# A change to a kernel

A Trainium2 kernel in raw Bass. Each change is traced through the code before it is run; then its result is given, and at the end why.

## The inputs

From the reference program:

~~~python
D_MODEL = 1024
BATCH = 1
SEQ = 1024
DEPTH = 2
N_MEM = 256
D_MAIN = D_MODEL
N_POOL_GROUPS = 4
POOL_WINDOWS = (2, 4, 8, 16)
POOL_GROUP = D_MAIN // N_POOL_GROUPS
FOX_HEADS = 16
FOX_HEAD_DIM = D_MAIN // FOX_HEADS
MEM_HEADS = 4
MEM_HEAD_DIM = 128
D_MEM = MEM_HEADS * MEM_HEAD_DIM
D_MIX = D_MAIN + D_MEM
D_IN = 2 * D_MIX
N_A = DEPTH // 2
N_B = DEPTH - N_A
Q_BLOCK = 128
ALPHA = (2 * DEPTH) ** 0.25
BETA = (8 * DEPTH) ** -0.25
LN_EPS = 1e-5
DEPTH_2 = 1
MIX_WIDTH = D_MODEL
GMLP_WIDTH = MIX_WIDTH // 2
RWKV_WIDTH = MIX_WIDTH - GMLP_WIDTH
HEAD_DIM = 64
GMLP_HEADS = GMLP_WIDTH // HEAD_DIM
RWKV_HEADS = RWKV_WIDTH // HEAD_DIM
CHUNK = 128
DECAY_LORA = 32
ICLR_LORA = 32
GATE_LORA = 96
RWKV_PROJ = 3 * RWKV_WIDTH + DECAY_LORA + ICLR_LORA + GATE_LORA
IN_WIDTH = 2 * GMLP_WIDTH + RWKV_PROJ
N_GROUPS = 4
EXPERTS_PER_GROUP = 8
N_EXPERTS = N_GROUPS * EXPERTS_PER_GROUP
TOP_K = 2
EXPERT_HIDDEN = 512
MOE_BLOCK = 128
RMS_EPS = 1e-6
GN_EPS = 64e-5
def setup_inputs(seed=0):
    out = dict(first_inputs(seed))
    for name, value in second_inputs(seed + 1).items():
        if name != "x":
            out[name + "_2"] = value
    return out
def setup_inputs(seed=0):
    import zlib
    import numpy as np
    out = dict(_drawn_inputs(seed))
    spreads = {}
    factors = {'mem': 2.888,
     'w_mem_kv': 2.747,
     'pool_scale': 3.359,
     'ada_b_2': 4.137,
     'norm1_g_2': 3.245,
     'gmlp_ln_w_2': 8.0,
     'gmlp_ln_b_2': 8.0,
     'gmlp_bs_2': 3.234,
     'rwkv_w2_2': 8.0,
     'rwkv_k_k_2': 21.809,
     'rwkv_k_a_2': 4.827,
     'rwkv_gn_w_2': 8.0,
     'rwkv_gn_b_2': 39.903,
     'norm2_g_2': 3.248,
     'router_group_b_2': 8.0,
     'router_expert_b_2': 25.15}
    for name, (base, spread) in spreads.items():
        noise = np.random.default_rng([zlib.crc32(name.encode()), seed]).standard_normal(out[name].shape)
        drawn = base * np.exp(spread * noise) if base else spread * noise
        out[name] = __import__('jax').numpy.asarray(drawn.astype(out[name].dtype))
    for name, factor in factors.items():
        out[name] = (out[name] * factor).astype(out[name].dtype)
    return out
~~~

## The kernel

This version passes the check below. Parts that the changes do not touch are left out, as marked.

~~~python
import math
from contextlib import ExitStack
import concourse.bass as bass
from concourse import mybir
F32 = mybir.dt.float32
F32R = mybir.dt.float32r
BF16 = mybir.dt.bfloat16
I32 = mybir.dt.int32
U32 = mybir.dt.uint32
ALU = mybir.AluOpType
ACT = mybir.ActivationFunctionType
X = mybir.AxisListType.X
P = 128
D = 1024
S = 1024
NT = S // P
ND = D // P
HALF = 512
NH = S // HALF
# ... lines 20 to 31 left out
PAD = 16
# ... lines 33 to 35 left out
class Ring:
    def __init__(self, banks, full, free):
        self.banks, self.full, self.free = banks, full, free
        self.n, self.at = 0, {}
    def take(self, key):
        self.at[key] = self.n
        self.n += 1
        before = self.n - len(self.banks)
        return self.banks[self.at[key] % len(self.banks)], (before if before > 0 else None)
    def next(self):
        before = self.n + 1 - len(self.banks)
        return self.banks[self.n % len(self.banks)], (before if before > 0 else None)
    def nth(self, key):
        return self.at[key] + 1
    def bank(self, key):
        return self.banks[self.at[key] % len(self.banks)]
class Chain:
    def __init__(self, sem):
        self.sem, self.n = sem, 0
# ... lines 55 to 62 left out
    def sem(self, name):
        if self.of_stage is None:
            return self.ctx.enter_context(self.nc.semaphore(name))
        self.of_stage.append(self.nc.alloc_semaphore(name=name))
        return self.of_stage[-1]
# ... lines 68 to 75 left out
def wait(eng, sem, value):
    if value is not None and value > 0:
        eng.wait_ge(sem, value)
def keep_warm(nc, E, pe, ring, n):
    bank, free = ring.next()
    wait(pe, ring.free, free)
    for _ in range(n):
        nc.tensor.matmul(bank[:, 0:P], E.ident[:], E.ident[:], start=True, stop=True)
class SplitX:
    def __init__(self, nc, E, name):
        self.nc, self.E = nc, E
# ... lines 87 to 91 left out
        E = self.E
# ... lines 93 to 95 left out
class SplitProducts:
    def __init__(self, nc, E, name, st, used):
        self.nc, self.E, self.used = nc, E, used
        self.slots = [E.sb(f"{name}_{i}", [P, ND, P], ctx=st) for i in range(2)]
        self.landed = [E.sem(f"{name}_landed{i}") for i in range(2)]
        self.hi, self.lo = ([E.sb(f"{name}_{x}{i}", [P, ND, P], F32R, ctx=st) for i in range(2)] for x in ("hi", "lo"))
# ... lines 102 to 116 left out
    def project(self, pe, bank, n, hf):
        E, cols = self.E, slice(hf * HALF, (hf + 1) * HALF)
        if n < self.ahead:
            hi, lo = E.w0_hi[n], E.w0_lo[n]
        else:
            pe.wait_ge(self.split, n - self.ahead + 1)
            hi, lo = self.hi[n % 2], self.lo[n % 2]
# ... lines 124 to 210 left out
def stage_memory_kv(nc, E, A):
    with ExitStack() as st:
# ... lines 213 to 215 left out
        with nc.Block() as block:
# ... lines 217 to 242 left out
            def _(sp):
                win = A["w_in"][0].rearrange("(c p) n -> p c n", p=P)
# ... lines 245 to 258 left out
class MemoryAttention:
    def __init__(self, nc, E, layer, ringA, ringD, st):
        self.nc, self.E, self.ringA, self.ringD = nc, E, ringA, ringD
# ... lines 262 to 280 left out
    def turn(self, pe, h):
        nc, ring = self.nc, self.ringA
        for tp in range(NT // 2):
            bank, free = ring.take(("t", h, tp))
            wait(pe, ring.free, free)
            pe.wait_ge(self.scaled, h * (NT // 2) + tp + 1)
            for m in range(NM):
                for j in range(2):
                    last = nc.tensor.transpose(bank[:, (2 * m + j) * P:(2 * m + j + 1) * P],
                                               self.probs[:, 2 * tp + j, m * P:(m + 1) * P], self.E.ident[:])
            last.then_inc(ring.full, 1)
    def values(self, pe, h):
        nc, ring = self.nc, self.ringD
        pe.wait_ge(self.ringA.free, self.ringA.nth(("t", h, NT // 2 - 1)))
        for hf in range(NH):
            bank, free = ring.take(("o", h, hf))
            wait(pe, ring.free, free)
# ... lines 298 to 321 left out
        for hf in range(NH):
# ... lines 323 to 336 left out
    def evacuate(self, act, h):
        nc, ring = self.nc, self.ringA
        for tp in range(NT // 2):
            act.wait_ge(ring.full, ring.nth(("t", h, tp)))
            if h > 0 and tp == 0:
                act.wait_ge(self.ringD.full, self.ringD.nth(("o", h - 1, NH - 1)))
            nc.scalar.copy(self.probsT[:, :, tp * 2 * P:(tp + 1) * 2 * P],
                           ring.bank(("t", h, tp)).rearrange("p (m n) -> p m n", m=NM)).then_inc(ring.free, 1)
def stage_layer0(nc, E, A):
    with ExitStack() as st:
# ... lines 347 to 352 left out
        edge = E.sb("edge", [P, PAD], ctx=st)
        ringA = Ring(E.banks[0:4], E.sem("l0A_full"), E.sem("l0A_free"))
        ringD = Ring(E.banks[4:8], E.sem("l0D_full"), E.sem("l0D_free"))
        pm_set = E.sem("pm_set")
        attn = MemoryAttention(nc, E, 0, ringA, ringD, st)
        win = A["w_in"][0].rearrange("(c p) n -> p c n", p=P)
# ... lines 359 to 365 left out
        def used(eng, n):
            kind, c, _ = order[n]
            ring = ringD if kind in "uq" else ringA
            eng.wait_ge(ring.full, ring.nth((kind, n // 6, c, NH - 1)))
# ... lines 370 to 382 left out
        with nc.Block() as block:
            @block.tensor
            def _(pe):
                def project(g):
                    for kind, c, col in order[6 * g:6 * g + 6]:
                        n = 6 * g + (("u", "u", "g", "g", "q", "m").index(kind) + (c if kind in "ug" else 0))
                        ring = ringD if kind in "uq" else ringA
                        for hf in range(NH):
                            bank, free = ring.take((kind, g, c, hf))
                            wait(pe, ring.free, free)
                            split.project(pe, bank, n, hf).then_inc(ring.full, 1)
                project(0)
                for g in range(G):
# ... lines 396 to 403 left out
                    for c in range(2):
                        for hf in range(NH):
                            bank, free = ringD.take(("mix", g, c, hf))
                            wait(pe, ringD.free, free)
# ... lines 408 to 412 left out
            def _(sp):
                for n, (kind, c, col) in enumerate(order):
                    if n >= split.ahead:
                        split.load(sp, n, win[:, :, col * P:(col + 1) * P])
                    if n % 6 == 1:
                        g = n // 6
                        if g > 1:
                            sp.wait_ge(ringD.full, ringD.nth(("mix", g - 2, 1, NH - 1)))
# ... lines 421 to 424 left out
                sp.wait_ge(ringD.full, ringD.nth(("o", G - 1, NH - 1)))
# ... lines 426 to 445 left out
            def _(dve):
# ... lines 447 to 451 left out
                def pool_mean(g, c):
# ... lines 453 to 459 left out
                    if g > 0 and c == 0:
                        dve.wait_ge(ringD.full, ringD.nth(("mix", g - 1, 1, NH - 1)))
# ... lines 462 to 465 left out
                    dve.sem_inc(pm_set, 1)
                evacuate_dve(dve, 0)
                for g in range(G):
                    attn.maxima(dve, link, g)
                    attn.normalise(dve, link, g)
                    dve.wait_ge(ringD.free, ringD.nth(("u", g, 1, NH - 1)))
# ... lines 472 to 475 left out
                    dve.wait_ge(ringA.free, ringA.nth(("m", g, 0, NH - 1)))
# ... lines 477 to 487 left out
class NormTurn:
    def __init__(self, nc, E, name, ring, st, rows_set, to, scale, shift):
        self.nc, self.E, self.ring, self.rows_set, self.to, self.scale, self.shift = nc, E, ring, rows_set, to, scale, shift
# ... lines 491 to 509 left out
    def turn(self, pe, t):
        nc, ring = self.nc, self.ring
        pe.wait_ge(self.xn_set, t + 1)
        for h in range(2):
            bank, free = ring.take(("t", t, h))
            wait(pe, ring.free, free)
            for c in range(4):
                last = nc.tensor.transpose(bank[:, c * P:(c + 1) * P], self.rows[t % 2][:, (4 * h + c) * P:(4 * h + c + 1) * P], self.E.ident[:])
            last.then_inc(ring.full, 1)
# ... lines 519 to 527 left out
def stage_out(nc, E, A, layer, rows_in, rows_out, modulate=False, whole=NY):
    n = f"{layer}"
    with ExitStack() as st:
        SPLIT = NY - whole
        if layer == 0:
# ... lines 533 to 551 left out
        ln_landed, x_hi_set, whole_used = E.sem("ln_landed" + n), E.sem("out_x_hi_set" + n), E.sem("whole_used" + n)
        var_set, dev_set, rows_set = E.sem("var_set" + n), E.sem("dev_set" + n), E.sem("rows_set" + n)
        ringD = Ring(E.banks[0:4], E.sem("outD_full" + n), E.sem("outD_free" + n))
        ringA = Ring(E.banks[4:8], E.sem("outA_full" + n), E.sem("outA_free" + n))
        norm = NormTurn(nc, E, "n1", ringA, st, rows_set, E.xT, E.mod[:, ND:2 * ND], E.mod[:, 0:ND]) if modulate else None
        with nc.Block() as block:
            @block.tensor
            def _(pe):
                def turn(t):
                    if modulate:
                        norm.turn(pe, t)
                        return
                    pe.wait_ge(rows_set, t + 1)
                    for h in range(2):
                        bank, free = ringA.take(("t", t, h))
                        wait(pe, ringA.free, free)
                        for c in range(4):
                            last = nc.tensor.transpose(bank[:, c * P:(c + 1) * P], xs[t % NX][:, (4 * h + c) * P:(4 * h + c + 1) * P], E.ident[:])
                        last.then_inc(ringA.full, 1)
                for t in range(NT):
                    banks = []
                    for hf in range(2):
                        bank, free = ringD.take(("y", t, hf))
                        wait(pe, ringD.free, free)
# ... lines 576 to 578 left out
                    for c, hf in by_chunk if t < NT - 1 else by_half:
                        first, final = c == 0, c == NY - 1
                        if t == 0 and layer == 0 and c < 2:
# ... lines 582 to 589 left out
                        if c < whole:
                            rows = E.wo_first[c][:, cols] if layer == 0 and c < 2 else wo[:, c, cols]
# ... lines 592 to 597 left out
                        if final:
                            last.then_inc(ringD.full, 1)
                        if layer == 1 and t == NT - 1 and c == whole - 1 and hf == 1:
# ... lines 601 to 609 stand in the diff
                    if t >= NX:
                        sp.wait_ge(stored[t % NX], 16 * (t // NX))
                        sp.wait_ge(ringA.full, ringA.nth(("t", t - NX, 1)))
                    sp.dma_start(xs[t % NX][:], rows_in[t * P:(t + 1) * P, :]).then_inc(x_landed[t % NX], 16)
                wv = A["w_out"][layer].rearrange("(c p) n -> p c n", p=P)
                for i in range(1, 6 if layer == 0 else 0):
                    sp.dma_start(wo[:, 2 * i:2 * i + 2, :], wv[:, 2 * i:2 * i + 2, :]).then_inc(wo_landed[i], 16)
                sp.dma_start(gain[:], A["ln_g"][layer:layer + 1, :].broadcast_to([P, D])).then_inc(ln_landed, 16)
# ... lines 618 to 624 stand in the diff
                        load_x(t - 1 + NX)
                if layer == 0:
# ... lines 627 to 636 stand in the diff
            def _(pool):
                for t in range(NT if SPLIT else 0):
                    cols = slice(t * P, (t + 1) * P)
# ... lines 640 to 646 left out
            def _(act):
# ... lines 648 to 651 left out
                def evacuate(t):
                    if modulate:
# ... lines 654 to 659 left out
                for t in range(NT):
                    act.wait_ge(var_set, t + 1)
                    nc.scalar.activation(dev[:], mv[:, 1:2], ACT.Sqrt, bias=E.eps_ln[:]).then_inc(dev_set, 1)
                    if modulate:
# ... lines 664 to 668 left out
            def _(dve):
# ... lines 670 to 681 left out
                for t in range(NT):
# ... lines 683 to 696 left out
                    if modulate:
# ... lines 698 to 700 left out
                if not modulate:
                    rest(NT - 1)
                E.chain_n = link.n
class Forget:
    def __init__(self, nc, E, A, ring, room, st):
        self.nc, self.E, self.A, self.ring = nc, E, A, ring
# ... lines 707 to 709 left out
        self.wf_lo, self.wf_hi = (E.sb("wf_" + x, [P, ND, FOX_HEADS], F32R, ctx=st) for x in ("lo", "hi"))
# ... lines 711 to 725 left out
        nc, E = self.nc, self.E
        pe.wait_ge(self.set["split"], 1)
        for hf in range(NH):
# ... lines 729 to 743 left out
    def biased(self, dve, link):
        V, ring, of = self.nc.vector, self.ring, self.set
        link(dve, V.memset(self.one, 1.0))
        for hf in range(NH):
# ... lines 748 to 750 left out
        dve.wait_ge(ring.free, ring.nth(("f", NH - 1)))
        V.tensor_scalar(self.low, self.z, 0.0, None, ALU.min).then_inc(of["logit"], 1)
    def sums(self, dve, link):
        V, of = self.nc.vector, self.set
# ... lines 755 to 758 left out
def stage_fox(nc, E, A):
# ... lines 760 to 762 left out
    with ExitStack() as st:
# ... lines 764 to 780 left out
        ringT = Ring(E.banks[4:6], E.sem("foxT_full"), E.sem("foxT_free"))
        ringP = Ring(E.banks[6:7], E.sem("foxP_full"), E.sem("foxP_free"))
# ... lines 783 to 785 left out
        win = A["w_in"][1].rearrange("(c p) n -> p c n", p=P)
# ... lines 787 to 823 left out
        with nc.Block() as block:
            @block.tensor
            def _(pe):
                def project(k, d0, d1):
                    kind, c, hf, m = pieces[k]
                    if d0 == 0:
                        bank, free = ringP.take((kind, c, hf))
                        wait(pe, ringP.free, free)
# ... lines 832 to 834 left out
                    hi, lo = w_hi[m % 2], w_lo[m % 2]
# ... lines 836 to 841 left out
                def scores(n):
                    c, i = n // NT, n % NT
                    wait(pe, score_free, 2 * n)
# ... lines 845 to 856 left out
                def turn(n, j):
                    pe.wait_ge(scaled, 2 * n + j + 1)
                    for s0, s1 in groups(n % NT):
                        bank, free = ringT.take(("t", n, j, s0))
                        wait(pe, ringT.free, free)
                        for s in range(s0, s1):
                            last = nc.tensor.transpose(bank[:, (s - s0) * P:(s - s0 + 1) * P], probs[j][:, s * P:(s + 1) * P], E.ident[:])
                        last.then_inc(ringT.full, 1)
                def turn_v(c, hf):
                    bank, free = ringT.take(("tv", c, hf))
                    wait(pe, ringT.free, free)
# ... lines 868 to 871 left out
                def values(c, g):
                    pe.wait_ge(ringT.free, ringT.nth(("tv", c, (2 * g + 1) // 4)))
                    wait(pe, y_free, c * 4 + g)
# ... lines 875 to 905 left out
            def _(sp):
                def load_w(m):
                    wait(sp, w_split, m - FIRST)
# ... lines 909 to 936 left out
            def _(act):
# ... lines 938 to 960 left out
                for n in range(STEPS + 1):
# ... lines 962 to 969 left out
                    if values_of(n):
                        c, g = values_of(n)
                        act.wait_ge(y_full, c * 4 + g + 1)
                        wait(act, y_free, c * 4 + g)
# ... lines 974 to 986 left out
            def _(dve):
# ... lines 988 to 1007 left out
                def turned_rest(n, j):
# ... lines 1009 to 1011 left out
                    for k, (s0, s1) in enumerate(groups(i)):
# ... lines 1013 to 1016 left out
                        dve.sem_inc(turned, 1)
# ... lines 1018 to 1022 left out
                for n in range(STEPS + 1):
# ... lines 1024 to 1036 left out
                    if v_half(n):
                        c, hf = v_half(n)
                        dve.wait_ge(v_hi_set, 2 * c + hf + 1)
                        tiles = v[:, 4 * hf:4 * hf + 4, :, :]
                        V.tensor_tensor(tiles[:, :, 1:3, :], ringT.bank(("tv", c, hf)).rearrange("p (t j n) -> p t j n", t=4, j=2),
                                        tiles[:, :, 0:4:3, :].bitcast(F32), ALU.subtract).then_inc(ringT.free, 1)
# ... lines 1043 to 1050 left out
def stage_memory_and_gates(nc, E, A, layer):
    n = f"{layer}"
    with ExitStack() as st:
        NW = 4
# ... lines 1055 to 1061 left out
        ringA = Ring(E.banks[0:4], E.sem("mA_full"), E.sem("mA_free"))
        ringD = Ring(E.banks[4:8], E.sem("mD_full"), E.sem("mD_free"))
# ... lines 1064 to 1074 left out
        win = A["w_in"][layer].rearrange("(c p) n -> p c n", p=P)
        def used(eng, m):
            kind, h = order[m]
            ring = ringD if kind == "q" else ringA
            eng.wait_ge(ring.full, ring.nth((kind, h) if kind in "kv" else (kind, h, NH - 1)))
        with nc.Block() as block:
            @block.tensor
            def _(pe):
                def memory(m):
# ... lines 1084 to 1086 left out
                    wait(pe, ringA.free, free)
# ... lines 1088 to 1095 left out
                def project(h):
                    for k, kind in enumerate("qm"):
                        m = KV + 2 * h + k
                        pe.wait_ge(w_split, m - KV + 1)
                        hi, lo = w_hi[m % 2], w_lo[m % NW]
                        ring = ringD if kind == "q" else ringA
                        for hf in range(NH):
                            cols = slice(hf * HALF, (hf + 1) * HALF)
                            bank, free = ring.take((kind, h, hf))
                            wait(pe, ring.free, free)
# ... lines 1106 to 1122 left out
                for h in range(MEM_HEADS):
                    pe.wait_ge(ringD.free, ringD.nth(("q", h, NH - 1)))
# ... lines 1125 to 1185 left out
            def _(act):
                def gate(h):
                    for hf in range(NH):
                        act.wait_ge(ringA.full, ringA.nth(("m", h, hf)))
                        nc.scalar.activation(E.yT[:, ND + h, hf * HALF:(hf + 1) * HALF], ringA.bank(("m", h, hf))[:], ACT.Silu).then_inc(ringA.free, 1)
                for m, (kind, h) in enumerate(order[0:KV]):
# ... lines 1192 to 1207 left out
            def _(dve):
                link = Chain(E.dve_chain)
                link.n = E.chain_n
                def queries(h):
                    for hf in range(NH):
# ... lines 1213 to 1229 left out
                for h in range(MEM_HEADS):
# ... lines 1231 to 1236 left out
                    dve.wait_ge(ringA.free, ringA.nth(("m", h, NH - 1)))
# ... lines 1238 to 1243 left out
GW = 512
RW = 512
HD = 64
NPAIR = RW // P
# ... lines 1248 to 1253 stand in the diff
UVW = 256
class Modulation:
    NG = 6 * D // HALF
# ... lines 1257 to 1261 left out
        self.nc, self.E, self.A, self.ring = nc, E, A, ring
# ... lines 1263 to 1273 left out
        A, gain = self.A, self.gain
        for to, src in ((self.c_cols[:], A["c_2_cols"]), (self.b[:], A["ada_b_2_cols"]),
                        (gain[:, 0:ND], A["norm1_g_2_cols"]), (gain[:, ND:2 * ND], A["norm2_g_2_cols"])):
# ... lines 1277 to 1279 left out
        for hf in range(2):
# ... lines 1281 to 1289 left out
        for hf in range(2):
# ... lines 1291 to 1297 left out
        V, to = self.nc.vector, self.sum[g % self.SUMS][:]
# ... lines 1299 to 1315 left out
    def total(self, pe, g):
        nc, E, part = self.nc, self.E, self.sum[g % self.SUMS]
        bank, free = self.ring.take(("ada", g))
        wait(pe, self.ring.free, free)
# ... lines 1320 to 1326 left out
    def take(self, dve, link, g):
        V, E, ring = self.nc.vector, self.E, self.ring
        dve.wait_ge(ring.full, ring.nth(("ada", g)))
        bank = ring.bank(("ada", g))
        if g in self.GATES:
            i, hf = self.GATES.index(g) // 2, g % 2
            dve.wait_ge(self.b_landed[hf], 16 * (i + 1))
            link(dve, V.tensor_tensor(self.rows[hf][:], bank[:], self.rows[hf][:], ALU.add))
            dve.sem_inc(ring.free, 1)
            dve.sem_inc(self.rows_set, 1)
        else:
            V.tensor_tensor(E.mod[:, 4 * g:4 * g + 4], bank[:, 0:4], self.b[:, 4 * g:4 * g + 4], ALU.add).then_inc(ring.free, 1)
    def gains(self, dve, link):
        V, E, ring = self.nc.vector, self.E, self.ring
# ... lines 1341 to 1344 left out
def stage_rwkv_pairs(nc, E, A):
    with ExitStack() as st:
        NW = 3
        w = [E.sb(f"wr_{i}", [P, ND, P], ctx=st) for i in range(NW)]
        w_landed = [E.sem(f"wr_landed{i}") for i in range(NW)]
        wl = E.w_lora
        wa2 = E.sb("wa2", [2 * LORA, RW], ctx=st)
        small = E.sem("rwkv_small")
# ... lines 1353 to 1359 stand in the diff
        blocksum = E.sb("blocksum", [P, P], ctx=st)
        restart = E.sb("restart", [P, S], ctx=st)
        E.sb("z_place", [P, 1 + S], ctx=st)
# ... lines 1363 to 1368 left out
        full = E.sb("m_full", [P, P], ctx=st)
# ... lines 1370 to 1375 left out
        abT, akT, rbT, rkT, Xm, XT, T1 = (E.sb(x, [P, 2, W], ctx=st) for x in ("abT", "akT", "rbT", "rkT", "Xm", "XT", "LX"))
        L = E.sb("L", [P, LEVELS, 2, W], ctx=st)
        aAV, GH = (E.sb(x, [P, 2, NT, 2 * HD], ctx=st) for x in ("aAV", "GH"))
# ... lines 1379 to 1386 stand in the diff
        mu_x_rest = [E.sb(f"mu_x_rest{i}", [n, 1], ctx=st) for i, (_, n) in enumerate(LORAS)]
        router_landed = E.sem("router_landed")
        modT, modT_set, mod_moved = E.sb("modT", [2 * ND, P], ctx=st), E.sem("modT_set"), E.sem("mod_rows_moved")
        uv_landed, uv_stored = E.sem("w_uv_landed"), [E.sem(f"uv_stored{i}") for i in range(2)]
        S_ = {x: E.sem("rw_" + x) for x in ("rest", "kept", "sq", "cc", "front", "level", "exp1", "exp2", "exp3", "stored", "tanh", "rstore", "ab")}
        w_in = A["w_in_2"][0].rearrange("(c p) n -> p c n", p=P)
        win = w_in[:, :, 2 * GW:]
# ... lines 1394 to 1400 left out
        units = [(q, t) for q in range(2 * GW // UVW) for t in range(NT)]
        assert sum(fill.values()) == len(units)
        script = [("lora",)]
# ... lines 1404 to 1410 left out
        for c in range(NPAIR):
            script.append(("turn", c))
# ... lines 1413 to 1424 left out
        with nc.Block() as block:
            @block.tensor
            def _(pe):
                def take(ring, key):
                    bank, free = ring.take(key)
                    wait(pe, ring.free, free)
                    return bank
# ... lines 1432 to 1440 stand in the diff
                                                        start=(d == 0), stop=(d == ND - 1))
                            last.then_inc(ringD.full, 1)
                def proj(c, kind):
                    m = 3 * c + KIND.index(kind)
                    pe.wait_ge(w_landed[m % NW], 16 * (m // NW + 1))
                    for hf in range(NH):
# ... lines 1447 to 1451 left out
                def small_(c):
                    pe.wait_ge(ringD.free, ringD.nth(("lora", 0, 1)))
                    pe.wait_ge(S_["tanh"], 1)
                    pe.wait_ge(small, 16 * E.n_small)
                    for hf in range(NH):
                        banks = [take(ringA, (name, c, hf)) for name in "wa"]
                        for bank, rows in zip(banks, (of_w, of_a)):
                            nc.tensor.matmul(bank[:], wa2[rows, c * P:(c + 1) * P], xwa[rows, hf * HALF:(hf + 1) * HALF],
                                             start=True, stop=True).then_inc(ringA.full, 1)
                def sums(c):
                    if c == 0:
                        pe.wait_ge(masks_set, E.n_masks)
                    pe.wait_ge(S_["sq"], c + 1)
                    for hf in range(NH):
                        bank = take(ringA, ("n", c, hf))
                        nc.tensor.matmul(bank[:], blocksum[:], tmp[:, hf * HALF:(hf + 1) * HALF], start=True, stop=True).then_inc(ringA.full, 1)
                def turn(c):
                    for x, src in (("v", v), ("k", k), ("b", bt), ("a", at)):
                        if x == "v":
                            pe.wait_ge(ringD.free, ringD.nth(("v", c, 1)))
                        if x == "k":
                            pe.wait_ge(S_["front"], c + 1)
                        for hf in range(NH):
                            bank = take(ringA, ("t" + x, c, hf))
                            for j in range(4):
                                t = 4 * hf + j
                                last = nc.tensor.transpose(bank[:, j * P:(j + 1) * P], src[:, t * P:(t + 1) * P], E.ident[:])
                            last.then_inc(ringA.full, 1)
                    bank = take(ringA, ("bonus", c))
                    for t in range(NT):
                        last = nc.tensor.matmul(bank[:, 2 * t:2 * t + 2], rate[:, t * P:(t + 1) * P], headsel[:], start=True, stop=True)
                    last.then_inc(ringA.full, 1)
# ... lines 1484 to 1507 left out
                def level(c, m):
                    for j in range(2):
                        pe.wait_ge(S_["level"], 2 * (LEVELS * c + m - 1) + j + 1)
# ... lines 1511 to 1526 left out
                def av(c):
                    pe.wait_ge(ringA.free, ringA.nth(("ta", c, NH - 1)))
# ... lines 1529 to 1588 left out
            def _(sp):
# ... lines 1590 to 1597 left out
                def load(m):
# ... lines 1599 to 1601 left out
                    sp.dma_start(w[m % NW][:], win[:, :, col:col + P]).then_inc(w_landed[m % NW], 16)
# ... lines 1603 to 1619 left out
                def turn(c):
                    sp.wait_ge(ringA.free, ringA.nth(("tv", c, 1)))
                    sp.dma_start(E.v_dram[:, :, c * P:(c + 1) * P], tok["v"][:]).then_inc(S_["rstore"], 16)
                    if c == 0:
                        sp.wait_ge(ringA.free, ringA.nth(("mod",)))
                        sp.dma_start(E.mod_dram.rearrange("i (k p) -> (i k) p", p=P), modT[:]).then_inc(mod_moved, 16)
# ... lines 1626 to 1628 left out
                def tail(c):
# ... lines 1630 to 1633 left out
                    for to, src in ((E.mt_dram, MTs), (E.n_dram, Ns), (E.qt_dram, QTs)):
                        sp.dma_start(to[:, c * S:(c + 1) * S], src).then_inc(S_["stored"], 16)
                    sp.dma_start(E.yi_dram[:, :, c * P:(c + 1) * P], Yi).then_inc(S_["stored"], 16)
# ... lines 1637 to 1648 left out
                def ahead(m):
                    if m == 1:
                        sp.wait_ge(S_["front"], NPAIR)
# ... lines 1652 to 1661 left out
                steps = {"proj": proj, "turn": turn, "A": a_part, "tail": tail, "fill": fill_}
# ... lines 1663 to 1667 left out
                sp.wait_ge(S_["stored"], 64 * NPAIR)
# ... lines 1669 to 1672 left out
                sp.wait_ge(S_["rstore"], 16 * NPAIR)
            @block.gpsimd
            def _(pool):
# ... lines 1676 to 1714 left out
                pool.sem_inc(masks_set, E.n_masks)
                for c in range(NPAIR):
                    for m in range(1, LEVELS + 1):
                        for j in range(2):
                            if m == 1:
                                pool.wait_ge(S_["ab"], 2 * c + j + 1)
                            if c > 0:
                                pool.wait_ge(ringA.full, ringA.nth(("T1", c - 1, m, j)))
                                if m == 2:
                                    pool.wait_ge(S_["stored"], 64 * c)
                            nc.gpsimd.tensor_tensor(L[:, m - 1, j, :].rearrange("p (t n) -> p t n", t=NT), abT[:, j, :].rearrange("p (t n) -> p t n", t=NT),
                                                    m_level[:, m:m + 1, :].broadcast_to([P, NT, C]), ALU.mult).then_inc(S_["level"], 1)
            @block.scalar
            def _(act):
                def got(key):
                    act.wait_ge(ringA.full, ringA.nth(key))
                    return ringA.bank(key)
                def lora():
                    nc.scalar.copy(modT[:], got(("mod",))[0:2 * ND, 0:P]).then_inc(ringA.free, 1)
                    act.wait_ge(S_["rest"], 1)
                    for i, (_, n) in enumerate(LORAS):
                        to = (xwa, E.xg)[i]
                        for hf in range(NH):
                            act.wait_ge(ringD.full, ringD.nth(("lora", i, hf)))
                            nc.scalar.activation(to[:, hf * HALF:(hf + 1) * HALF], ringD.bank(("lora", i, hf))[0:n, :], ACT.Copy,
                                                 scale=mu_x_rest[i][:]).then_inc(S_["kept"], 1)
                    act.wait_ge(ringD.free, ringD.nth(("lora", 0, 1)))
                    nc.scalar.activation(xwa[of_w, :], xwa[of_w, :], ACT.Tanh).then_inc(S_["tanh"], 1)
                    act.wait_ge(ringD.free, ringD.nth(("lora", 1, 1)))
                    nc.scalar.activation(E.xg[:], E.xg[:], ACT.Sigmoid)
                def proj(c, kind):
# ... lines 1746 to 1754 left out
                    for hf in range(NH):
                        act.wait_ge(ringD.full, ringD.nth((kind, c, hf)))
                        nc.scalar.activation(to[:, hf * HALF:(hf + 1) * HALF], ringD.bank((kind, c, hf))[:], ACT.Copy,
                                             scale=mu_rest[:, col:col + 1]).then_inc(S_["kept"], 1)
                def small_(c):
                    for hf in range(NH):
                        for name, to, bias in (("w", lw, w0c), ("a", rate, a0c)):
                            bank = got((name, c, hf))
                            if c > 0 and hf == 0:
                                if name == "w":
                                    act.wait_ge(S_["front"], c)
# ... lines 1766 to 1769 left out
                    if c > 0:
                        act.wait_ge(S_["front"], c)
                    nc.scalar.activation(tmp[:], k[:], ACT.Square, scale=kkc[:, c:c + 1]).then_inc(S_["sq"], 1)
                def sums(c):
                    for hf in range(NH):
# ... lines 1775 to 1778 left out
                    act.wait_ge(S_["cc"], c + 1)
                    nc.scalar.activation(e2[:], cl[:], ACT.Exp, scale=-1.0).then_inc(S_["exp1"], 1)
                    nc.scalar.activation(cl[:], cl[:], ACT.Exp).then_inc(S_["exp2"], 1)
                    nc.scalar.activation(E.carry[:, c, :], E.carry[:, c, :], ACT.Exp)
                    nc.scalar.activation(lw[:], lw[:], ACT.Exp).then_inc(S_["exp3"], 1)
                def turn(c):
                    for x in "vkba":
                        for hf in range(NH):
                            bank = got(("t" + x, c, hf))
                            if x == "v" and hf == 0 and c > 0:
                                act.wait_ge(S_["rstore"], 16 * c)
                            if x == "a":
                                if hf == 0 and c > 0:
                                    act.wait_ge(ringA.full, ringA.nth(("GH", c - 1, 1, 1)))
                                to = aAV[:, :, 4 * hf:4 * hf + 4, 0:HD].rearrange("p j t n -> p t j n")
                                nc.scalar.copy(to, bank.rearrange("p (t j n) -> p t j n", t=4, j=2)).then_inc(ringA.free, 1)
                            else:
                                nc.scalar.copy(tok[x][:, 4 * hf:4 * hf + 4, :], bank.rearrange("p (t n) -> p t n", t=4)).then_inc(ringA.free, 1)
                    bank = got(("bonus", c))
                    nc.scalar.copy(E.bonus[:, :, 2 * c:2 * c + 2], bank[:, 0:2 * NT].rearrange("p (t j) -> p t j", t=NT)).then_inc(ringA.free, 1)
# ... lines 1799 to 1807 left out
                def a_part(c):
                    if c > 0:
                        act.wait_ge(S_["level"], 2 * LEVELS * c)
                    for j in range(2):
# ... lines 1812 to 1814 left out
                        last.then_inc(S_["ab"], 1)
# ... lines 1816 to 1840 left out
                steps = {"lora": lora, "proj": proj, "small": small_, "sums": sums, "turn": turn, "A": a_part, "AV": av, "level": level, "tail": tail,
                         "fill": fill_}
                for name, *args in script:
                    steps[name](*args)
            @block.vector
            def _(dve):
                link = Chain(E.dve_chain)
                link.n = E.chain_n
                def shifted(to, n, m, banks, kept):
                    V = nc.vector
                    with_m = lambda cols, bank, of_bank: V.scalar_tensor_tensor(to[:, cols], bank[0:n, of_bank], m, to[:, cols], ALU.mult, ALU.add)
                    dve.wait_ge(S_["kept"], kept + 1)
                    link(dve, with_m(slice(1, HALF), banks[0], slice(0, HALF - 1)))
                    dve.wait_ge(S_["kept"], kept + 2)
                    with_m(slice(HALF, HALF + 1), banks[0], slice(HALF - 1, HALF)).then_inc(ringD.free, 1)
                    with_m(slice(HALF + 1, S), banks[1], slice(0, HALF - 1)).then_inc(ringD.free, 1)
                def lora():
                    for i, (n, to) in enumerate(((2 * LORA, xwa), (GATE_LORA, E.xg))):
                        shifted(to, n, mu_x[i][:], [ringD.bank(("lora", i, hf)) for hf in range(NH)], 2 * i)
                def proj(c, kind):
                    i = KIND.index(kind)
                    to = {"r": r[c % 2], "k": k, "v": v}[kind]
                    shifted(to, P, mu[:, i * 4 + c:i * 4 + c + 1], [ringD.bank((kind, c, hf)) for hf in range(NH)], 4 + 2 * (3 * c + i))
                def small_(c):
                    V = nc.vector
                    dve.wait_ge(ringD.free, ringD.nth(("k", c, 1)))
# ... lines 1867 to 1877 left out
                    V.tensor_tensor(lw[:], cl[:], lw[:], ALU.subtract).then_inc(S_["cc"], 1)
                def sums(c):
# ... lines 1880 to 1892 left out
                    dve.wait_ge(S_["exp1"], c + 1)
# ... lines 1894 to 1897 left out
                    dve.wait_ge(S_["exp2"], c + 1)
                    link(dve, V.tensor_tensor(R[:], R[:], cl[:], ALU.mult))
                    dve.wait_ge(S_["exp3"], c + 1)
                    V.scalar_tensor_tensor(at[:], at[:], -1.0, lw[:], ALU.mult, ALU.mult).then_inc(S_["front"], 1)
                def turn(c):
                    pass
                def av(c):
                    pass
                def a_part(c):
# ... lines 1907 to 1911 left out
                    for name, to, m in (("ab", XT, None), ("X", Xm, m_low0), ("ak", akT, m_up), ("rb", rbT, m_upeq), ("rk", rkT, m_upeq)):
                        for j in range(2):
                            key = (name, c, j)
                            dve.wait_ge(ringD.full, ringD.nth(key))
                            if name == "ab":
                                dve.wait_ge(S_["ab"], 2 * c + j + 1)
# ... lines 1918 to 1955 left out
                nc.vector.tensor_scalar(mu_x_rest[0][:], mu_x[0][:], -1.0, 1.0, ALU.mult, ALU.add).then_inc(S_["rest"], 1)
# ... lines 1957 to 1973 left out
def stage_mix(nc, E, A, rows_in, rows_out, normed_out, y_slots):
# ... lines 1975 to 1977 left out
    with ExitStack() as st:
# ... lines 1979 to 2013 left out
        ringA = Ring(E.banks[0:2], E.sem("mixA_full"), E.sem("mixA_free"))
        ringO = Ring(E.banks[2:4], E.sem("mixO_full"), E.sem("mixO_free"))
        ringD = Ring(E.banks[4:8], E.sem("mixD_full"), E.sem("mixD_free"))
# ... lines 2017 to 2023 left out
        with nc.Block() as block:
            @block.tensor
            def _(pe):
                def take(ring, key):
                    bank, free = ring.take(key)
                    wait(pe, ring.free, free)
                    return bank
# ... lines 2031 to 2050 left out
                def rwkv_rows(t):
# ... lines 2052 to 2064 left out
                    nc.tensor.matmul(bank[:], E.xg[:, t * P:(t + 1) * P], g2[:], start=True, stop=True).then_inc(ringD.full, 1)
                def turn(t):
                    pe.wait_ge(sems["ya"], t + 1)
                    pe.wait_ge(sems["yb"], t + 1)
                    for h in range(2):
                        bank = take(ringA, ("yT", t, h))
                        for k in range(4):
                            last = nc.tensor.transpose(bank[:, k * P:(k + 1) * P], y[t % 2][:, (4 * h + k) * P:(4 * h + k + 1) * P], E.ident[:])
                        last.then_inc(ringA.full, 1)
# ... lines 2074 to 2404 left out
def stage_experts(nc, E, A, normed, x_rows, y_slots):
    NR = N_GROUPS + EXPERTS
    with ExitStack() as st:
# ... lines 2408 to 2419 left out
        before = sb("before", [P, P])
# ... lines 2421 to 2430 left out
        xg, xm = [sb("xg0", [P, D]), odd[0]], [sb("e_xm", [P, ND, P])] * 2
# ... lines 2432 to 2483 left out
        with nc.Block() as block:
# ... lines 2485 to 2659 left out
            def _(pool):
# ... lines 2661 to 2676 left out
                for b in range(LOOPED):
                    if b >= 2:
                        pool.wait_ge(M["xT_full"], 2 * (b - 1))
                    gather(xg[b % 2][:], b).then_inc(xg_in[b % 2], 16)
                pool.wait_ge(R["over"], 1)
                filled = pool.value_load(n_over[0:1, 0:1], min_val=0, max_val=OVER)
                with pool.If(filled > 1):
                    pool.wait_ge(M["xT_full"], 2 * LOOPED)
                    for j in range(OVER - 1):
                        if j >= 1:
                            pool.wait_ge(O["xT_full"], 2 * j)
                        gather(xg[0][:], LOOPED + j).then_inc(O["xg_landed"], 16)
            @block.scalar
            def _(act):
# ... lines 2691 to 2719 left out
                def modulate(b):
# ... lines 2721 to 2758 left out
            def _(dve):
# ... lines 2760 to 2767 left out
                def lo(x, b):
# ... lines 2769 to 2833 left out
                def modulate(m, b, s):
# ... lines 2835 to 2989 left out
def build_program(nc, A):
    with ExitStack() as ctx:
        E = Env(nc, ctx)
        E.psum = ctx.enter_context(nc.psum_tensor("psum", [P, 8 * HALF], F32))
        E.banks = [E.psum[:, i * HALF:(i + 1) * HALF] for i in range(8)]
        E.dve_chain = E.sem("dve_chain")
        E.chain_n = 0
        E.kv_landed = [E.sem(f"mkv_landed{i}") for i in range(2)]
        E.out_stored = E.sem("out_stored")
        E.w0_landed = [E.sem(f"w0_first_landed{i}") for i in range(2)]
# ... lines 3000 to 3005 stand in the diff
        E.w1_landed = [E.sem(f"w1_landed{i}") for i in range(2)]
        E.ncum_rows = nc.dram_tensor("ncum_rows", (FOX_HEADS, S), F32, kind="Internal").ap()
        x1_rows = nc.dram_tensor("x1_rows", (S, D), F32, kind="Internal").ap()
# ... lines 3009 to 3013 left out
        E.ident = E.sb("ident", [P, P])
        E.ones = E.sb("ones", [P, P])
        E.eps_ln = E.sb("eps_ln", [P, 1])
        E.eps_rms = E.sb("eps_rms", [P, 1])
        E.eps_gn = E.sb("eps_gn", [P, 1])
        E.mod = E.sb("mod", [P, 6 * ND])
        E.mod_rows = E.sb("mod_rows", [P, 2 * ND])
        E.mod_dram = nc.dram_tensor("mod_by_row", (2, D), F32, kind="Internal").ap()
        E.causal = E.sb("causal", [P, P])
        E.icount = E.sb("icount", [P, len(POOL_WINDOWS), PAD])
        E.pool_scale = E.sb("pool_scale", [P, ND])
        E.b_forget = E.sb("b_forget_col", [FOX_HEADS, 1])
        E.gates = nc.dram_tensor("gate_rows_dram", (P, 2 * D), F32, kind="Internal").ap()
        E.v_dram, E.yi_dram = (nc.dram_tensor(x, (P, NT, RW), F32, kind="Internal").ap() for x in ("v_rows", "yi_rows"))
        E.uv_dram = nc.dram_tensor("uv_rows_dram", (P, NT, 2 * GW), F32, kind="Internal").ap()
        E.mt_dram, E.n_dram, E.qt_dram = (nc.dram_tensor(x, (P, NPAIR * S), F32, kind="Internal").ap() for x in ("mt", "n", "qt"))
        E.n_small, E.n_masks = 11, 1
        far = lambda name, st: E.sb(name, [P, ND, S], ctx=st, side="right")
        halves = lambda name, st: [E.sb(name + n, [P, ND, S], F32R, ctx=st) for n in ("_hi", "_lo")]
        with ExitStack() as later:
            E.sb("logits_place", [P, NT, N_GROUPS + EXPERTS], ctx=later)
            E.w_lora = E.sb("w_lora", [P, ND, 2 * LORA + GATE_LORA], ctx=later)
        with ExitStack() as first:
# ... lines 3037 to 3042 left out
            with ExitStack() as memory:
# ... lines 3044 to 3047 left out
                with ExitStack() as whole:
                    E.xT = far("x0T", whole)
# ... lines 3050 to 3072 left out
            E.xT = far("hT", modulated)
            E.run(stage_out, A, 1, x1_rows, x2_rows, modulate=True, whole=2)
        E.logits = E.sb("logits", [P, NT, N_GROUPS + EXPERTS])
        with ExitStack() as second:
            E.sb("w_lora_kept", [P, ND, 2 * LORA + GATE_LORA], ctx=second)
# ... lines 3078 to 3080 left out
            E.xg = E.sb("xg", [GATE_LORA, S], ctx=second)
            E.rw = E.sb("rw", [P, ND, N_GROUPS + EXPERTS], ctx=second)
            E.rb = E.sb("rb", [P, N_GROUPS + EXPERTS], ctx=second)
            E.hT = E.xT
            with ExitStack() as ahead:
                E.w_o = E.sb("w_o", [P, ND, D], ctx=ahead)
                E.ws = E.sb("ws", [P, GW // HD, P], ctx=ahead)
# ... lines 3088 to 3108 left out
    arrays, A = {}, {}
# ... lines 3110 to 3120 left out
        A[name] = nc.dram_tensor(f"in_{name}", a.shape, _mybir.dt.from_np(a.dtype), kind="ExternalInput").ap()
# ... lines 3122 to 3125 left out
~~~

## The check

Each version is built for the chip and then run in the instruction-level simulator with its race detector on. The run must end, and the outputs must be finite and agree with the reference within bounds. A version can fail by a data race, a semaphore race, a deadlock, NaN or inf, wrong values, a read of memory that it has not written, or a refusal by the build. The simulator fills memory that was never written with NaN and refuses most reads of bytes that still belong to an earlier tile.

## Change 1, to the kernel above

~~~diff
--- before.py
+++ after.py
@@ -601,9 +601,24 @@
                             last.then_inc(whole_used, 1)
                     if t > 0:
                         turn(t - 1)
-                keep_warm(nc, E, pe, ringD, 30 if modulate else 14)
-                turn(NT - 1)
-                keep_warm(nc, E, pe, ringD, 10)
+                def low_rank_ahead(i):
+                    bank, free = ringD.take(("lora", i))
+                    wait(pe, ringD.free, free)
+                    lo, n = LORAS[i]
+                    for d in range(ND):
+                        last = nc.tensor.matmul(bank[0:n, :], E.w_lora[:, d, lo:lo + n], E.xT[:, d, 0:HALF], start=(d == 0), stop=(d == ND - 1))
+                    last.then_inc(E.lora_ahead, 1)
+                if modulate:
+                    pe.wait_ge(E.w_lora_landed, 16)
+                    pe.wait_ge(ringA.free, ringA.nth(("t", NT // 2 - 1, 1)))
+                    low_rank_ahead(0)
+                    turn(NT - 1)
+                    ringD.take("unused")
+                    low_rank_ahead(1)
+                else:
+                    keep_warm(nc, E, pe, ringD, 14)
+                    turn(NT - 1)
+                    keep_warm(nc, E, pe, ringD, 10)
             @block.sync
             def _(sp):
                 def load_x(t):
@@ -618,7 +633,11 @@
                 sp.dma_start(shift[:], A["ln_b"][layer:layer + 1, :].broadcast_to([P, D])).then_inc(ln_landed, 16)
                 for t in range(NX):
                     load_x(t)
+                win = A["w_in_2"][0].rearrange("(c p) n -> p c n", p=P)
                 for t in range(NT):
+                    if layer == 1 and t == NT - 1:
+                        sp.wait_ge(whole_used, 1)
+                        sp.dma_start(E.w_lora[:], win[:, :, 2 * GW + 3 * RW:2 * GW + 3 * RW + 2 * LORA + GATE_LORA]).then_inc(E.w_lora_landed, 16)
                     sp.wait_ge(rows_set, t + 1)
                     sp.dma_start(rows_out[t * P:(t + 1) * P, :], xs[t % NX][:]).then_inc(stored[t % NX], 16)
                     if t >= 1 and t - 1 + NX < NT:
@@ -627,10 +646,6 @@
                     wkv = A["w_mem_kv"][1].rearrange("(c p) n -> p c n", p=P)
                     for i in range(2):
                         sp.dma_start(E.w1[i][:], wkv[:, :, i * P:(i + 1) * P]).then_inc(E.w1_landed[i], 16)
-                else:
-                    win = A["w_in_2"][0].rearrange("(c p) n -> p c n", p=P)
-                    sp.wait_ge(whole_used, 1)
-                    sp.dma_start(E.w_lora[:], win[:, :, 2 * GW + 3 * RW:2 * GW + 3 * RW + 2 * LORA + GATE_LORA]).then_inc(E.w_lora_landed, 16)
                 for i in range(NX):
                     sp.wait_ge(stored[i], 16 * ((NT - 1 - i) // NX + 1))
             @block.gpsimd
@@ -1248,6 +1263,7 @@
 C = 64
 NC = S // C
 LORA, GATE_LORA = 32, 96
+LORAS = ((0, 2 * LORA), (2 * LORA, GATE_LORA))
 DECAY = math.exp(-0.5)
 LEVELS = 5
 UNITS = 4
@@ -1353,7 +1369,6 @@
         cols = E.sb("rwkv_cols", [P, 12 + 4 * 6], ctx=st)
         mu, w0c, a0c, kkc, kac, rkc = (cols[:, 0:12], *(cols[:, 12 + 4 * i:16 + 4 * i] for i in range(5)))
         ka1 = cols[:, 32:36]
-        LORAS = ((0, 2 * LORA), (2 * LORA, GATE_LORA))
         mu_x = [E.sb(f"mu_x{i}", [n, 1], ctx=st) for i, (_, n) in enumerate(LORAS)]
         xwa = E.sb("xwa", [2 * LORA, S], ctx=st)
         of_w, of_a = slice(0, LORA), slice(LORA, 2 * LORA)
@@ -1379,8 +1394,8 @@
         flat = lambda m: L[:, m - 1, :, :].rearrange("p j n -> p (j n)")
         MTs, Ns, QTs = flat(2), flat(3), flat(4)
         Yi = flat(5).rearrange("p (t n) -> p t n", t=NT)
-        ringA = Ring(E.banks[0:4], E.sem("rwA_full"), E.sem("rwA_free"))
-        ringD = Ring(E.banks[4:8], E.sem("rwD_full"), E.sem("rwD_free"))
+        ringA = Ring(E.banks[4:8], E.sem("rwA_full"), E.sem("rwA_free"))
+        ringD = Ring(E.banks[0:4], E.sem("rwD_full"), E.sem("rwD_free"))
         w_uv = E.sb("w_uv", [P, ND, UVW], ctx=st)
         uv_rows = [E.sb(f"uv_rows{i}", [P, UVW], ctx=st) for i in range(2)]
         mu_rest = E.sb("mu_rest", [P, 12], ctx=st)
@@ -1432,9 +1447,11 @@
                 def lora():
                     bank = take(ringA, ("mod",))
                     nc.tensor.transpose(bank[0:2 * ND, 0:P], E.mod[:, 3 * ND:5 * ND], E.ident[:]).then_inc(ringA.full, 1)
-                    pe.wait_ge(E.w_lora_landed, 16)
                     for i, (lo, n) in enumerate(LORAS):
-                        for hf in range(NH):
+                        take(ringD, ("lora", i, 0))
+                        pe.wait_ge(E.lora_ahead, i + 1)
+                        pe.sem_inc(ringD.full, 1)
+                        for hf in range(1, NH):
                             bank = take(ringD, ("lora", i, hf))
                             for d in range(ND):
                                 last = nc.tensor.matmul(bank[0:n, :], wl[:, d, lo:lo + n], E.hT[:, d, hf * HALF:(hf + 1) * HALF],
@@ -3000,6 +3017,7 @@
         E.wo_first_landed = [E.sem(f"wo_first_landed{i}") for i in range(2)]
         E.wo1_landed = [E.sem(f"wo1_ahead_landed{i}") for i in range(6)]
         E.w_lora_landed = E.sem("w_lora_ahead_landed")
+        E.lora_ahead = E.sem("lora_ahead")
         E.cx_landed = [E.sem(f"cx_landed{t}") for t in range(NT)]
         E.gain_landed = E.sem("final_gain_landed")
         E.mix_ahead = {x: E.sem("mix_ahead_" + x) for x in ("o", "ws", "ln", "small")}
~~~

### Trace

1. The hunks, in order.
- `stage_out` PE tail: `modulate` drops both `keep_warm` calls. It gains `low_rank_ahead(0)`, `ringD.take("unused")` and `low_rank_ahead(1)`. Touched: ringD banks 0 and 2 (bank 1 only taken), `E.w_lora`, `E.xT[:, d, 0:HALF]`, `E.w_lora_landed`, `E.lora_ahead`, ringA.free.
- `stage_out` SP: the `E.w_lora` load moves from the end to the top of trip t = 7 of layer 1, still behind `whole_used`.
- `LORAS` moves to module level with the same values.
- `stage_rwkv_pairs`: ringA and ringD swap banks (A gets 4:8, D gets 0:4).
- `lora()` on PE: the hf = 0 matmuls and the `w_lora_landed` wait go. `pe.wait_ge(E.lora_ahead, i + 1)` and `pe.sem_inc(ringD.full, 1)` come in, and the loop starts at hf = 1.
- `build_program`: new semaphore `E.lora_ahead`.

2. Does the bank of each early product match the later ring? In `stage_out` the y groups take numbers 0 to 15. `("lora", 0)` is number 16, bank 16 % 4 = 0. "unused" is 17, bank 1. `("lora", 1)` is 18, bank 2. In `stage_rwkv_pairs`, ringD starts at 0: ("lora",0,0) is bank 0, ("lora",0,1) bank 1, ("lora",1,0) bank 2, ("lora",1,1) bank 3. Both rings use `E.banks[0:4]`, so the banks agree.

3. Are those banks free in `stage_out`? Number 16 gives before = 17 - 4 = 13. Bank 0 last held number 12 (t = 6, hf = 0), the 13th group, so free >= 13 covers it. Number 18 gives 15, and bank 2 last held number 14, the 15th group. The "unused" take has its wait discarded, but nothing is written there by this stage. The count agrees with the use.

4. Is the first half of `E.xT` complete? Columns 0:512 are tiles t = 0 to 3. `ringA.nth(("t", 3, 1))` is number 7, plus 1 = 8. Before this point PE has issued `turn(6)`, whose last take is number 13 and already waited for free >= 10. The evacuation lines are left out, but free is the semaphore on which their completion is signalled. The second-half columns belong to hf = 1 and are still read in the next stage.

5. Can the moved load hang? SP at t = 7 waits for `whole_used`, incremented by PE at t = 7, c = 1, hf = 1. PE needs loaded x rows and free y banks for that, and nothing from the moved load. SP has passed rows_set >= 7, and with two or more xs slots no load remains behind t = 7. PE waits for `w_lora_landed` after all of its t = 7 matmuls, hence after the increment SP wants. No cycle is visible.

6. Does the earlier load overwrite live bytes? `w_lora` is laid out under `later` and then its place is reused by tiles of `first`. The guard is still `whole_used`, on the last matmul reading the whole chunks in hf = 1; on `by_half` hf = 0 is already past. The Trainium skill's TensorE page says matmuls complete in program order, so earlier PE reads are finished. Which tiles lie at those bytes is in omitted lines, so nothing more is established. The reader uses the same handle `E.w_lora` that the DMA writes, after 16 increments.

7. Are shapes legal? `bank[0:n, :]` with n = 64 then 96, moving 512 columns, output 512 fp32 = 2048 bytes, one bank. `start` at d = 0 and `stop` at d = 7 give one group of eight. Slices `[:, d, 0:64]` and `[:, d, 64:160]` fit the 160 columns. These are the same operands as the removed work.

8. Does the bank swap in `stage_rwkv_pairs` hurt? `("mod",)` is written to bank 4, whose last earlier use was ringA number 12 in `stage_out`. The boundary between stages goes through `E.run` and `Block`, which are not printed. Keys and counts of both rings are unchanged: ("lora",0,0) 1, ("lora",0,1) 2, ("lora",1,0) 3, ("lora",1,1) 4.

9. Does each ringD.full value still mean its own bank? PE in trip i = 0: `wait_ge(E.lora_ahead, 1)` passes, since the early product raised it; `pe.sem_inc(ringD.full, 1)` gives 1. Bank 0 really is complete, because lora_ahead was attached to its last matmul. Then eight matmuls for ("lora",0,1) into bank 1 are issued, with `last.then_inc(ringD.full, 1)` meant to give 2.

10. PE in trip i = 1: the take is number 2, with no free wait. `pe.wait_ge(E.lora_ahead, 2)` is met already from the earlier stage. Then `pe.sem_inc(ringD.full, 1)` comes straight behind the eight matmuls. Does it wait for them? The Trainium skill's PSUM page describes semaphore operations as sequencer-only: the sequencer waits for earlier instructions to be dispatched, not completed, and an increment there is no completion signal. The matmul queue is 64 deep, so eight matmuls do not hold the sequencer back.

11. The values reached: full can go 1 (sem_inc), 2 (second sem_inc), and only then 3 (completion of bank 1). ScalarE runs `act.wait_ge(ringD.full, ringD.nth(("lora", 0, 1)))`, that is >= 2, and reads bank 1. That wait can be met by the second `sem_inc` while the group in bank 1 is still accumulating. Alternatively it is met by the matmul's completion. Two unordered increments can satisfy one wait.

12. Does another line order them? `S_["rest"]` concerns `mu_x_rest`; the first ACTIVATE waits only for full >= 1. Nothing between the bank 1 group and the second `sem_inc` waits for full, for free, or for a completion of that group. Elsewhere a `dve.sem_inc(ring.free, 1)` follows a `link(...)`, whose body is omitted; here there is no such call at all. The suspicion stands.

13. Could it be seen on the data as well? Yes: the ScalarE read of bank 1 and the PE write to it are then unordered, in one bank and its quadrants. That consequence follows from the semaphore fault, which is met at the wait itself.

14. Weighing: banks, half of xT, load order and shapes hold in the printed lines. The fault is the bare `sem_inc` on ringD.full after an unfinished counted matmul group. The forecast is a semaphore race, with the data race on bank 1 as the nearest alternative.

Verdict before the run: it fails with a semaphore race (chance of passing: 17 in 100).

### Result

The version failed with a semaphore race.

~~~text
SemaphoreRace: Activation (I-18401) waits for semaphore $138 rwD_full >= 2, which can be met by PE (I-13395) (incremented it to 2) and also by PE (I-13395) (incremented it to 2), PE (I-13397) (incremented it to 3), PE (I-13405) (incremented it to 4): on hardware the wait may pass after either.
~~~

## Trying a fix

Steps 10 and 11 found this. By instruction spacing, I-13395 likely ends the ("lora", 0, 1) group, I-13397 is the second sem_inc on rwD_full, and I-13405 ends ("lora", 1, 1). The repair must order that sem_inc behind I-13395's completion; only PE, its issuer, can do so.

~~~diff
--- before.py
+++ after.py
@@ -1451,4 +1451,5 @@
                         take(ringD, ("lora", i, 0))
                         pe.wait_ge(E.lora_ahead, i + 1)
+                        wait(pe, ringD.full, ringD.nth(("lora", i, 0)) - 1)
                         pe.sem_inc(ringD.full, 1)
                         for hf in range(1, NH):
~~~

For i = 0 the value is 0 and no wait is emitted. For i = 1 it is 2, so the second sem_inc follows both increments that ScalarE's wait counts. PE can complete bank 1 without that sem_inc, so no cycle arises. The sequence stays 1, 2, 3, 4. Remaining risk is a fault hidden until now, in the stage boundary, the early product or the reused place of E.w_lora; the printed lines show none, so passing is likely. Chance of passing: 86 in 100.

The patched version passed the check.

The pass confirms that the added wait closes the race and that the check finds no second fault; the patched version was not run on a chip. It cures the fault and keeps the change. PE gives up issuing the i = 1 group while bank 1's group is unfinished. "must order that sem_inc behind I-13395's completion" is too strong: with no bare increment at all, the readers of the early products could wait for `E.lora_ahead`, with the counts of `ringD.full` lowered to match.

## Why change 1 failed

The deciding rule is on the Trainium skill's PSUM page: a sequencer increment follows dispatch, not completion. An increment that a wait did not count is safe when it is ordered after the wait or after the increments that the wait counted; the second `sem_inc` was ordered after neither. Before the change every lora increment of `ringD.full` was attached to a matmul. A chip could read bank 1 mid-accumulation or raise `PSUM_COLLISION` (not run).

The trace in hindsight. The forecast before the run was right, by the reported cause. Steps 10 to 12 decided it, and they hold. Step 6 rests on the left-out order of `by_half` and on an unprinted layout; step 8 leaves the stage boundary in `E.run` open, and step 4 relies on omitted evacuation lines. The failing result settles none of these. The patched version leaves all three as they were and passed, so the simulator found no fault in them, though the lines remain unseen. The bank 1 data race of step 13 is a consequence of the same increment, not run separately.

To carry over. When a bare `sem_inc` raises a semaphore that engine instructions also raise, take each wait that does not count it, and check that it is ordered after that wait or after the increments which the wait counts. Its place behind those instructions in the queue does not give that order.
